# A change to a kernel

A Trainium2 kernel in raw Bass. Each change is traced through the code before it is run; then its result is given, and at the end why.

## The inputs

From the reference program:

~~~python
D_MODEL = 1024
BATCH = 1
SEQ = 512
DEPTH = 2
GRID_W = 64
CTX_LEN = 256
POOL_W = 256
POOL_WINDOWS = (2, 4, 8, 16)
POOL_GROUP = POOL_W // len(POOL_WINDOWS)
CONV_W = 256
CONV_K = 31
DIFF_W = 256
DIFF_HEADS = 4
DIFF_DH = DIFF_W // (2 * DIFF_HEADS)
NA_W = 256
NA_HEADS = 4
NA_DH = NA_W // NA_HEADS
NA_ROWS = 8
NA_COLS = 16
D_MIX = POOL_W + CONV_W + DIFF_W + NA_W
D_FF = 2816
N_MOD = 9
ROPE_BASE = 10000.0
EPS = 1e-6
LN_EPS = 1e-5
Q_BLOCK = 128
NEG_INF = -1e30
OFF_POOL = 0
OFF_CONV = OFF_POOL + POOL_W
OFF_DIFF = OFF_CONV + 2 * CONV_W
OFF_NA = OFF_DIFF + 3 * DIFF_W
D_IN = OFF_NA + 3 * NA_W
kernel_name = "hybrid_parallel_mixer_dit_block"
_drawn_inputs = setup_inputs
def setup_inputs(seed: int = 0) -> dict:
    key = jax.random.key(seed)
    ks = jax.random.split(key, 23)
    nrm = lambda k, shape, s: jax.random.normal(k, shape, jnp.float32) * s
    L, D = DEPTH, D_MODEL
    return {
        'x': nrm(ks[0], (BATCH, SEQ, D), 1.0),
        'c': nrm(ks[1], (BATCH, D), 1.0),
        'ctx': nrm(ks[2], (BATCH, CTX_LEN, D), 1.0),
        'c_ctx': nrm(ks[3], (D,), 1.0),
        'w_mod': nrm(ks[4], (L, D, N_MOD * D), 0.5 * D ** -0.5),
        'b_mod': nrm(ks[5], (L, N_MOD * D), 0.02),
        'g_norm': 1.0 + nrm(ks[6], (L, 3, D), 0.1),
        'ffn_in': nrm(ks[7], (L, 2, D, 2 * D_FF), D ** -0.5),
        'ffn_out': nrm(ks[8], (L, 2, D_FF, D), D_FF ** -0.5),
        'w_in': nrm(ks[9], (L, D, D_IN), D ** -0.5),
        'w_out': nrm(ks[10], (L, D_MIX, D), D_MIX ** -0.5),
        'pool_w': nrm(ks[11], (L, len(POOL_WINDOWS), POOL_GROUP, POOL_GROUP), POOL_GROUP ** -0.5),
        'pool_scale': 1.0 + nrm(ks[12], (L, POOL_W), 0.1),
        'conv_dw': nrm(ks[13], (L, CONV_K, CONV_W), CONV_K ** -0.5),
        'conv_dw_b': nrm(ks[14], (L, CONV_W), 0.02),
        'conv_ln_g': 1.0 + nrm(ks[15], (L, CONV_W), 0.1),
        'conv_ln_b': nrm(ks[16], (L, CONV_W), 0.02),
        'conv_pw': nrm(ks[17], (L, CONV_W, CONV_W), CONV_W ** -0.5),
        'conv_pw_b': nrm(ks[18], (L, CONV_W), 0.02),
        'diff_lambda': nrm(ks[19], (L, 4, DIFF_DH), 0.1),
        'diff_subln_g': 1.0 + nrm(ks[20], (L, 2 * DIFF_DH), 0.1),
        'na_rpb': nrm(ks[21], (L, NA_HEADS, 2 * NA_ROWS - 1, 2 * NA_COLS - 1), 0.1),
        'g_final': 1.0 + nrm(ks[22], (D,), 0.1),
    }
def setup_inputs(seed=0):
    import zlib
    import numpy as np
    out = dict(_drawn_inputs(seed))
    spreads = {}
    factors = {'pool_scale': 2.944,
     'conv_dw_b': 8.0,
     'conv_ln_g': 3.703,
     'conv_ln_b': 23.158,
     'conv_pw_b': 8.0,
     'diff_lambda': 5.851,
     'diff_subln_g': 3.66,
     'na_rpb': 45.157}
    for name, (base, spread) in spreads.items():
        noise = np.random.default_rng([zlib.crc32(name.encode()), seed]).standard_normal(out[name].shape)
        drawn = base * np.exp(spread * noise) if base else spread * noise
        out[name] = jnp.asarray(drawn.astype(out[name].dtype))
    for name, factor in factors.items():
        out[name] = (out[name] * factor).astype(out[name].dtype)
    return out
~~~

## The kernel

This version passes the check below. Parts that the changes do not touch are left out, as marked.

~~~python
import math
import numpy as np
import concourse.bass as bass
from concourse import mybir
F32 = mybir.dt.float32
F32R = mybir.dt.float32r
ALU = mybir.AluOpType
ACT = mybir.ActivationFunctionType
AX_X = mybir.AxisListType.X
P = 128
D = 1024
LAYERS = 2
LAT = 512
CTX = 256
TOK = LAT + CTX
DC = D // P
# ... lines 17 to 20 left out
GRID_W = 64
GRID_H = LAT // GRID_W
NA_COLS = 16
RPB_R = 15
RPB_C = 31
CONV_K = 31
HALO = CONV_K // 2
W = 256
WC = W // P
HEADS = 4
DH = 64
DIFF_DH = 32
EPS = 1e-6
# ... lines 34 to 40 stand in the diff
MOD_COLS = 256
MOD_BLOCKS = N_MOD * D // MOD_COLS
MOD_ALL = LAYERS * MOD_BLOCKS
MOD_STEPS = 2 * DC
MOD_FIRST = 2 * D // MOD_COLS
# ... lines 46 to 50 left out
POOL_LEN = PPAD + LAT + PPAD + CTX + PPAD
# ... lines 52 to 55 left out
        self.name, self.layer, self.half, self.group = name, layer, half, group
        self.pairs, self.kc, self.tokens, self.first = pairs, kc, tokens, first
        self.next_kc = 0
# ... lines 59 to 67 left out
    for layer in range(LAYERS):
        last = layer == LAYERS - 1
        for half in range(2):
# ... lines 71 to 78 left out
PHASES = plan_phases()
# ... lines 80 to 86 left out
MOD_PLAN = plan_mod_blocks()
# ... lines 88 to 110 left out
def z_segments(layer):
    if layer < LAYERS - 1:
# ... lines 113 to 115 left out
SEMAPHORES = [
    *(f"mod_first{b}" for b in range(MOD_FIRST)), "qk_hi", "qk_lo", "stacked0", "stacked1", "cond", "x_in", "first_step", "mod_rounded", "mod_parts",
    "inputs", "mixer_consts", "const_rows",
# ... lines 119 to 125 stand in the diff
    "pool_step", "pool_tables", "pool_d", "pool_mm", "pool_out", "mixer_weights", "blocks_zero",
    "v_turned", "v_ready0", "v_ready1", "band_raw", "band_step", "band_ready",
    "scores", "neg_max", "exp", "stat", "sums_inverted", "probs", "half_scaled", "turned", "probs_t", "pv", "head_out",
    "head_sq", "head_sum", "head_sqrt", "head_rstd", "head_norm", "final", "out_stored",
]
class Tally:
    def __init__(self, engine, sems):
        self.engine, self.sems, self.n = engine, sems, {}
    def wait(self, name, more=1):
        self.n[name] = self.n.get(name, 0) + more
        self.engine.wait_ge(self.sems[name], self.n[name])
    def skip(self, name, more=1):
        self.n[name] = self.n.get(name, 0) + more
# ... lines 139 to 141 left out
def trunk(nc, xT, cond, w_mod, b_mod, gains, g_final, w_up, w_down, w_in, w_out, pool_w, conv_pw,
          conv_vec, conv_taps, lam_in, subln, rpb, consts, rope, pool_inv, masks, out):
    sems = {name: nc.alloc_semaphore(name) for name in SEMAPHORES}
# ... lines 145 to 147 left out
        at = (at + 31) // 32 * 32 if at is not None else None
# ... lines 149 to 166 left out
    gain_f = place("gain_f", [P, DC])
# ... lines 168 to 170 left out
    gates = place("gates", [P, 2, DC])
    eps_t = place("eps_t", [P, 2])
    ones = place("ones", [P, P])
# ... lines 174 to 187 left out
    act_buf = place("act_buf", [P, TOK])
    hid_buf = place("hid_buf", [P, TOK])
    at_sq = cursor[0]
    sq = [place(f"sq{s}", [P, TOK]) for s in range(2)]
    at_rstd = cursor[0]
    rstd = place("rstd", [P, POOL_LEN])
    at_ssq = cursor[0]
    ssq = place("ssq", [P, TOK])
# ... lines 196 to 198 left out
    y_hi = place("y_hi", [P, DC, TOK], F32R)
    y_lo = place("y_lo", [P, DC, TOK], F32R)
# ... lines 201 to 209 left out
    o_final = place("o_final", [P, DC, LAT], at=at_y)
# ... lines 211 to 231 left out
    ps = nc.alloc_psum_tensor("ps", [P, 8 * 512], F32)
    slot = [ps[:, 0:1024], ps[:, 1024:2048]]
    turn = ps[:, 2048:3072]
    outs = ps[:, 3072:4096]
    mod_ps = ps[:, 3072:3080].rearrange("p (t c n) -> p t c n", t=2, c=2)
    mod_start_ps = ps[:, 3072:3072 + 4 * DC].rearrange("p (c t) -> p c t", t=2)
    slot_free = ["slot_free0", "slot_free1"]
# ... lines 239 to 246 stand in the diff
        return engine.Fori(a, b)
# ... lines 248 to 254 stand in the diff
        return sum(2 * len(attention_steps(n < LAYERS - 1)) for n in range(layer))
    def diff_scores(layer):
        return 2 * sum(s[0] == "diff" for s in attention_steps(layer < LAYERS - 1))
    def turned_before(layer):
        return sum(sum(len(s[2]) for s in attention_steps(n < LAYERS - 1)) for n in range(layer))
    with nc.Block() as block:
        @block.sync
        def _(sp):
            def load(dst, src, name="inputs"):
                sp.dma_start(dst, src).then_inc(sems[name], 16)
# ... lines 265 to 285 left out
                    sp.wait_ge(sems["split_lo"], 2 * i + (p.first + s - 1))
                sp.dma_start(raw[s][:, 0:p.kc, :], source(p, i, s)).then_inc(sems[raw_loaded[s]], 16)
            def stack_heads(layer):
                scored = scores_before(layer)
                per_head = diff_scores(layer) // HEADS
                for h in range(HEADS):
# ... lines 292 to 300 left out
                    for s in range(2):
# ... lines 302 to 304 left out
                        parts = {"q_hi": qk_hi[c][rows, 0:nq], "q_lo": qk_lo[rows, c, 0:nq],
                                 "k_hi": qk_hi[WC + c][rows, :], "k_lo": qk_lo[rows, WC + c, :]}
                        for tile, names in ((stacks[h][s], ("q_hi", "q_hi", "q_lo")), (stacks[h][2 + s], ("k_hi", "k_lo", "k_hi"))):
                            for r, name in enumerate(names):
                                src = parts[name]
                                n = nq if name[0] == "q" else TOK
                                sp.dma_start(tile[DIFF_DH * r:DIFF_DH * r + DIFF_DH, 0:n].bitcast(F32), src.bitcast(F32)).then_inc(sems[f"stacked{h % 2}"], 16)
            for p in PHASES:
# ... lines 313 to 315 left out
                if p.name == "mix_out":
                    for s in range(2):
                        fetch(p, 0, s)
                    stack_heads(p.layer)
                start = 1 if p is PHASES[0] or p.name == "mix_out" else 0
# ... lines 321 to 329 stand in the diff
            pool.memset(ones[:, :], 1.0).then_inc(sems["const_rows"], 1)
            pool.memset(eps_t[:, 0:1], EPS).then_inc(sems["const_rows"], 1)
            t.wait("const_rows", 2)
            pool.tensor_copy(one_r[:, :], ones[:, 0:2]).then_inc(sems["const_rows"], 1)
            pool.memset(eps_t[:, 1:2], LN_EPS).then_inc(sems["const_rows"], 1)
            def fetch_mod(b, wait=True):
                if wait:
                    pool.wait_ge(sems["mod_step"], MOD_STEPS * b - MOD_STEPS * MOD_FIRST)
                pool.dma_start(mod_raw[:, :, :], w_mod[b]).then_inc(sems["mod_raw"], 16)
            ones2 = ones[:, 0:1].rearrange("p (a b) -> p a b", a=1).to_broadcast([P, 2, MOD_COLS])
            def round_mod(b):
                pool.wait_ge(sems["mod_step"], MOD_STEPS * b - MOD_STEPS * (MOD_FIRST - 1))
                pool.tensor_tensor(mod_hi[:, :, :], mod_acc[:, :, :], ones2, ALU.mult).then_inc(sems["mod_rounded"], 1)
                pool.wait_ge(sems["mod_rounded"], b - (MOD_FIRST - 1))
                pool.tensor_tensor(mod_lo[:, :, :], mod_acc[:, :, :], mod_hi[:, :, :].bitcast(F32),
                                   ALU.subtract).then_inc(sems["mod_parts"], 1)
# ... lines 346 to 353 stand in the diff
                    a = DH * (g % 2)
                    pool.dma_start(pool_sb[a:a + DH, g // 2, a:a + DH], pool_w[layer, g]).then_inc(sems["mixer_weights"], 16)
                pool.dma_start(pw_sb[:, :, :], conv_pw[layer]).then_inc(sems["mixer_weights"], 16)
                pool.wait_ge(sems["y_lo"], y_count(layer, 1))
                for c, buf in enumerate((act_buf, hid_buf)):
                    pool.dma_start(buf[:, :], pool_inv[:, c, :]).then_inc(sems["pool_tables"], 16)
                t.wait("pool_tables", 32)
                def step(instruction):
                    instruction.then_inc(sems["pool_step"], 1)
                    t.wait("pool_step")
                parts = ((0, LAT, POOL_LAT0), (LAT, TOK, POOL_CTX0))[:1 if layer == LAYERS - 1 else 2]
# ... lines 365 to 413 left out
                for k, (kind, h, tiles, ctx, last) in enumerate(attention_steps(layer < LAYERS - 1)):
                    if kind == "na":
# ... lines 416 to 421 left out
                        elif na_step == 3:
# ... lines 423 to 425 left out
                    e = (k % 2) * 2 + 1
                    t.wait("sums_inverted")
# ... lines 428 to 445 stand in the diff
            def split_hi(p, i, s, ahead):
                kc = ahead
                if not kc:
                    return
                act.wait_ge(sems["unit_done"], 2 * i + (p.first + s + 1))
                act.wait_ge(sems[raw_loaded[s]], 16 * i + 16 * (p.first // 2 + 2))
                act.activation(w_hi[s][:, 0:kc, :], raw[s][:, 0:kc, :], ACT.Copy).then_inc(sems["split_hi"], 1)
            def square(src, s, tokens, wait_buffer):
# ... lines 454 to 477 stand in the diff
            for b in range(MOD_FIRST):
                act.dma_start(mod_start[:, b, :, :], w_mod[b]).then_inc(sems[f"mod_first{b}"], 16)
            t.wait("cond", 16)
            act.activation(cact[:, :, :], cvec[:, :, :], ACT.Silu).then_inc(sems["cond_silu"], 1)
            t.wait("x_in", 16)
            t.wait("const_rows", 4)
# ... lines 484 to 490 stand in the diff
                act.activation(w_hi[s][:, 0:DC, :], raw[s][:, 0:DC, :], ACT.Copy).then_inc(sems["split_hi"], 1)
            make_y(0, 0, TOK)
            def up(p, mods):
                n = p.tokens
                h0 = hidden[0]
                pair0 = p.first // 2
                def body(i, ahead):
                    act.wait_ge(sems["unit_done"], 2 * i + (p.first + 1))
                    act.activation(act_buf[:, 0:n], slot[0][:, 0:n], ACT.Silu).then_inc(sems["slot_free0"], 1)
                    split_hi(p, i, 0, ahead)
                    split_hi(p, i, 1, ahead)
                    act.wait_ge(sems["slot_free1"], i + (pair0 + 1))
                    act.activation(h_hi[:, i, 0:n], hid_buf[:, 0:n], ACT.Copy).then_inc(sems["hidden_hi"], 1)
                act.wait_ge(sems["y_lo"], y_made[0])
# ... lines 505 to 511 left out
            def down(p, mods, squares):
                n = p.tokens
                pair0 = p.first // 2
                s0 = ssq_made[0]
                def body(i, ahead):
                    for s in range(2):
                        split_hi(p, i, s, ahead)
                        if squares:
                            act.wait_ge(sems[slot_free[s]], i + (pair0 + 1))
# ... lines 521 to 533 stand in the diff
                        act.wait_ge(sems["unit_done"], 2 * i + (p.first + s + 1))
                        act.activation(z[:, 2 * i + s, 0:tokens], slot[s][:, 0:tokens], func).then_inc(sems[slot_free[s]], 1)
                        split_hi(p, i, s, ahead)
                for a, b, tokens in z_segments(p.layer):
                    func = ACT.Sigmoid if a == CONV_G // 2 else ACT.Copy
                    if b - a == 1:
                        body(a, tokens, func, p.kc if b < p.pairs else p.next_kc)
# ... lines 541 to 543 left out
            def mixer(layer):
# ... lines 545 to 642 left out
                for m in range(DC):
                    act.activation(y_hi[:, m, 0:n], mixed[m][:, 0:n], ACT.Copy).then_inc(sems["y_hi"], 1)
                y_made[0] += DC
            for p, (b0, mods) in zip(PHASES, MOD_PLAN):
                if p.name == "up":
                    up(p, mods)
# ... lines 649 to 666 stand in the diff
            y_made, ssq_made, squares_made, hidden = [0], [0], [0], [0]
            def split_lo(p, i, s, ahead):
                kc = ahead
                if not kc:
                    return
                dve.wait_ge(sems["split_hi"], 2 * i + (p.first + s + 3))
                dve.tensor_tensor(w_lo[s][:, 0:kc, :], raw[s][:, 0:kc, :], w_hi[s][:, 0:kc, :].bitcast(F32),
                                  ALU.subtract).then_inc(sems["split_lo"], 1)
            def mod_block(b):
                dve.wait_ge(sems["mod_raw"], 16 * b - 16 * (MOD_FIRST - 1))
                if not isinstance(b, int) or b > MOD_FIRST:
                    dve.wait_ge(sems["mod_sum"], b - (MOD_FIRST - 1))
                for k in range(DC):
                    for tok in range(2):
                        c = cact[:, tok, k:k + 1]
                        if k:
                            dve.wait_ge(sems["mod_step"], MOD_STEPS * b + (2 * k + tok - 1 - MOD_STEPS * MOD_FIRST))
                        if k == 0:
                            ins = dve.tensor_scalar(mod_acc[:, tok, :], mod_raw[:, k, :], c, None, ALU.mult)
                        else:
                            ins = dve.scalar_tensor_tensor(mod_acc[:, tok, :], mod_raw[:, k, :], c, mod_acc[:, tok, :],
                                                           ALU.mult, ALU.add)
                        ins.then_inc(sems["mod_step"], 1)
            def mod_finish(b):
                dve.wait_ge(sems["mod_sum"], b - (MOD_FIRST - 2))
                dve.tensor_tensor(mod_vec[:, :, bass.ds(2 * b, 2)], mod_ps[:, :, :, 0],
                                  mod_bias[:, :, bass.ds(2 * b, 2)].to_broadcast([P, 2, 2]),
                                  ALU.add).then_inc(sems["mod_vec"], 1)
            def add_squares(m_first, s, tokens, made):
                if m_first:
                    dve.tensor_copy(ssq[:, 0:tokens], sq[s][:, 0:tokens]).then_inc(sems["sum_squares"], 1)
# ... lines 698 to 729 stand in the diff
                h0 = hidden[0]
                def body(i, ahead, with_mod):
                    if with_mod:
                        mod_block(b0 + i)
                    split_lo(p, i, 0, ahead)
                    dve.wait_ge(sems["unit_done"], 2 * i + (p.first + 2))
                    dve.wait_ge(sems["slot_free0"], i + (pair0 + 1))
                    if h0 or not isinstance(i, int) or i:
                        dve.wait_ge(sems["hidden_lo"], i + h0)
                    else:
                        dve.wait_ge(sems["y_lo"], y_made[0])
                    dve.tensor_tensor(hid_buf[:, 0:n], act_buf[:, 0:n], slot[1][:, 0:n], ALU.mult).then_inc(sems["slot_free1"], 1)
                    split_lo(p, i, 1, ahead)
                    dve.wait_ge(sems["hidden_hi"], i + (h0 + 1))
                    dve.tensor_tensor(h_lo[:, i, 0:n], hid_buf[:, 0:n], h_hi[:, i, 0:n].bitcast(F32), ALU.subtract).then_inc(sems["hidden_lo"], 1)
                    if with_mod:
                        mod_finish(b0 + i)
# ... lines 747 to 753 left out
            def down(p, b0, mods, squares, gate):
                n = p.tokens
                s0, q0 = ssq_made[0], squares_made[0]
                mods_ready(p.layer, gate)
                a = mod_chunk(p.layer, gate)
                if p.group == 0:
# ... lines 760 to 766 stand in the diff
                        dve.wait_ge(sems["unit_done"], 2 * i + (p.first + s + 1))
                        for k, (lo, hi) in kinds(n):
                            ins = dve.scalar_tensor_tensor(x[:, 2 * i + s, lo:hi], slot[s][:, lo:hi],
                                                           gates[:, k, bass.ds(2 * i + s, 1)], x[:, 2 * i + s, lo:hi],
# ... lines 771 to 790 stand in the diff
                taps = [0]
                with_ctx = layer < LAYERS - 1
                conv_out = CONV_OUT if with_ctx else LAT
                def convolve(n):
                    for _ in range(n):
# ... lines 796 to 798 left out
                        src = conv_u[:, c, k:k + conv_out]
# ... lines 800 to 943 left out
                    dve.tensor_tensor(y_lo[:, m, 0:n], mixed[m][:, 0:n], y_hi[:, m, 0:n].bitcast(F32), ALU.subtract).then_inc(sems["y_lo"], 1)
                y_made[0] += DC
            t.wait("cond_silu")
            def first_sums(blocks):
                for j in blocks:
                    dve.wait_ge(sems[f"mod_first{2 * j + 1}"], 16)
                    for k in range(DC):
                        for tok in range(2):
                            src, c = mod_start[:, 2 * j + 1, k, :], cact[:, tok, k:k + 1]
# ... lines 953 to 961 left out
            for m in range(DC - 1):
                dve.wait_ge(sems["square"], m + 1)
                add_squares(m == 0, m % 2, TOK, m)
# ... lines 965 to 971 stand in the diff
                dve.wait_ge(sems["split_hi"], s + 1)
                dve.tensor_tensor(w_lo[s][:, 0:DC, :], raw[s][:, 0:DC, :], w_hi[s][:, 0:DC, :].bitcast(F32), ALU.subtract).then_inc(sems["split_lo"], 1)
            dve.wait_ge(sems["mod_sum"], 1)
# ... lines 975 to 1013 stand in the diff
                    for c in range(MOD_COLS // P):
                        for part in (mod_hi, mod_lo):
# ... lines 1016 to 1029 stand in the diff
                def body(i, first, with_mod, tokens):
                    def unit_ready(s):
# ... lines 1032 to 1046 stand in the diff
                    parts = [(a, b, False, tokens) for a, b, tokens in z_segments(p.layer)]
# ... lines 1048 to 1054 stand in the diff
                            body(i, False, with_mod, tokens)
            def mixer(layer):
                with_ctx = layer < LAYERS - 1
                n = TOK if with_ctx else LAT
                pairs_done = unit_pairs(layer, "mix_in") + Z_UNITS // 2
                for s in range(2):
                    pe.wait_ge(sems[slot_free[s]], pairs_done)
                for k in range(TOK // P):
                    if k >= 2:
                        t.wait(("v_ready0", "v_ready1")[k % 2])
                    for c in range(2 * WC):
                        src = z[:, (DIFF_V, DIFF_V + 1, NA_V, NA_V + 1)[c], P * k:P * k + P]
                        mm = pe.transpose(turn[:, 512 * (k % 2) + P * c:512 * (k % 2) + P * c + P], src, ident[:, :])
# ... lines 1068 to 1140 left out
                for k in range(len(steps) + 3):
# ... lines 1142 to 1161 left out
                    if pv_from is not None and pv_from <= k < pv_from + spread[heads]:
# ... lines 1163 to 1172 left out
                        for key, of_ctx in products[share * (k - pv_from):share * (k - pv_from + 1)]:
                            if of_ctx:
                                n_key = key - LAT // P
                                mm = pe.matmul(outs[rows, LAT:TOK], v_sb[:, key, col:col + DH], ctx_probs[heads % 2][:, n_key, :],
                                               start=(n_key == 0), stop=(key == TOK // P - 1))
                            else:
                                mm = pe.matmul(outs[rows, 0:LAT], v_sb[:, key, col:col + DH], probs_t[:, heads % 2, key, :],
# ... lines 1180 to 1189 left out
                t.skip("exp", 2)
                pe.wait_ge(sems["exp"], t.n["exp"])
            t.wait("cond_silu")
# ... lines 1193 to 1199 stand in the diff
                        mm = pe.matmul(mod_start_ps[:, MOD_COLS // P * b + c, :], mod_start[:, b, k, P * c:P * c + P],
                                       cact[:, :, k], start=(k == 0), stop=(k == DC - 1))
            t.wait("inputs", 16 * 11)
            for j in range(MOD_FIRST // 2):
                pe.wait_ge(sems["first_step"], MOD_STEPS * (j + 1))
                for tok in range(2):
                    for c in range(MOD_COLS // P):
# ... lines 1207 to 1231 stand in the diff
def _weight_units(w, groups=1):
    rows, cols = w.shape
    return w.reshape(groups, rows // groups // P, P, cols // P, P).transpose(0, 3, 2, 1, 4)
def _constants():
    pairsum = np.kron(np.eye(2), np.ones((DH, DH))).astype(np.float32)
# ... lines 1237 to 1246 left out
    scale = np.float32(DIFF_DH ** -0.5)
# ... lines 1248 to 1255 left out
    c0 = np.clip(q - NA_COLS // 2, 0, GRID_W - NA_COLS)[:, None]
# ... lines 1257 to 1263 left out
    tokens = np.concatenate([x[0], ctx[0]], 0)
# ... lines 1265 to 1268 left out
    bias = _feature_major(b_mod.reshape(-1))
# ... lines 1270 to 1301 left out
~~~

## The check

Each version is built for the chip and then run in the instruction-level simulator with its race detector on. The run must end, and the outputs must be finite and agree with the reference within bounds. A version can fail by a data race, a semaphore race, a deadlock, NaN or inf, wrong values, a read of memory that it has not written, or a refusal by the build. The simulator fills memory that was never written with NaN and refuses most reads of bytes that still belong to an earlier tile.

## Change 1, to the kernel above

~~~diff
--- before.py
+++ after.py
@@ -34,7 +34,7 @@
 LN_EPS = 1e-5
 POOL_WINDOWS = (2, 4, 8, 16)
 RPB_PAD = 64
-LAG = 3
+LAG = (3, 5)
 CONV_A, CONV_G, POOL_U, DIFF_Q, DIFF_K, DIFF_V, NA_Q, NA_K, NA_V = range(0, 18, 2)
 Z_UNITS = 18
 Z_COLUMNS = [W, 2 * W, 0, 3 * W, 4 * W, 5 * W, 6 * W, 7 * W, 8 * W]
@@ -119,7 +119,7 @@
     "raw_loaded0", "raw_loaded1", "split_hi", "split_lo", "unit_done", "slot_free0", "slot_free1",
     "mod_raw", "mod_sum", "mod_vec", "cond_silu", "mod_step",
     "hidden_hi", "hidden_lo", "square", "sum_squares", "norm_sum", "norm_sqrt", "rstd",
-    "normed", "affine", "y_hi", "y_lo", "scale_ready", "gates_ready",
+    "early_done", "updated", "normed0", "normed1", "affine", "y_hi", "y_lo", "scale_ready", "gates_ready",
     "rope_tables", "rope_step", "rope_done", "lam_in", "lam_exp", "lam_step", "lam_ready",
     "zeros", "conv_u", "conv_acc", "conv_mean", "conv_cent", "conv_sq", "conv_var", "conv_sqrt",
     "conv_rstd", "conv_norm", "conv_act", "conv_pw", "conv_out",
@@ -239,8 +239,16 @@
     raw_loaded = ["raw_loaded0", "raw_loaded1"]
     def spans(tokens):
         return ((0, LAT), (LAT, TOK)) if tokens == TOK else ((0, LAT),)
+    def halves(tokens):
+        return ((0, LAT, 0), (LAT, TOK, 1)) if tokens == TOK else ((0, LAT // 2, 0), (LAT // 2, LAT, 0))
     def kinds(tokens):
         return tuple(enumerate(spans(tokens)))
+    def next_norm(p):
+        if p.name == "mix_out":
+            return p.layer, 2
+        if p.half == 0:
+            return p.layer, 1
+        return (p.layer + 1, 0) if p.layer + 1 < LAYERS else None
     def mod_chunk(layer, i):
         return (layer * N_MOD + i) * DC
     def loop(engine, a, b):
@@ -248,7 +256,7 @@
     def lam_init(layer):
         return 0.8 - 0.6 * math.exp(-0.3 * layer)
     def y_count(layer, norm):
-        return DC * (4 * layer + norm + 1)
+        return 7 * DC * layer + 2 * DC * (norm + 1)
     def unit_pairs(layer, name):
         return next(p.first // 2 for p in PHASES if p.layer == layer and p.name == name)
     def scores_before(layer):
@@ -321,9 +329,10 @@
                 with loop(sp, start, p.pairs) as i:
                     for s in range(2):
                         fetch(p, i, s)
-            sp.wait_ge(sems["final"], DC)
-            sp.dma_start(out, o_final[:, :, :]).then_inc(sems["out_stored"], 16)
-            sp.wait_ge(sems["out_stored"], 16)
+            for half, (a, b, _) in enumerate(halves(LAT)):
+                sp.wait_ge(sems["final"], DC * (half + 1))
+                sp.dma_start(out[:, :, a:b], o_final[:, :, a:b]).then_inc(sems["out_stored"], 16)
+            sp.wait_ge(sems["out_stored"], 32)
         @block.gpsimd
         def _(pool):
             t = Tally(pool, sems)
@@ -346,8 +355,7 @@
             def mixer(layer, mods_before):
                 pool.wait_ge(sems["mod_step"], MOD_STEPS * (mods_before - MOD_FIRST))
                 pool.dma_start(rope_t[:, :, :], rope).then_inc(sems["rope_tables"], 16)
-                t.n["norm_sum"] = 1 + 3 * layer
-                t.wait("norm_sum")
+                pool.wait_ge(sems["norm_sum"], 2 * (2 + 3 * layer))
                 pool.memset(pool_sb[:, :, :], 0.0).then_inc(sems["blocks_zero"], 1)
                 t.wait("blocks_zero")
                 for g in range(4):
@@ -428,18 +436,35 @@
                     factor = nrsum[:, e - 1:e] if kind == "diff" else rsum[:, e:e + 1]
                     factor = factor.to_broadcast([P, keys.stop - keys.start])
                     pool.tensor_tensor(e_sb[:, e, keys], e_sb[:, e, keys], factor, ALU.mult).then_inc(sems["half_scaled"], 1)
-            for p, (b0, n) in zip(PHASES, MOD_PLAN):
+            def normalize(tokens):
+                a, b, _ = halves(tokens)[1]
+                norms[0] += 1
+                pool.wait_ge(sems["rstd"], 2 * norms[0])
+                for m in range(DC):
+                    if m >= 2:
+                        pool.wait_ge(sems["affine"], 2 * DC * (norms[0] - 1) + DC + m - 1)
+                    pool.tensor_tensor(sq[m % 2][:, a:b], x[:, m, a:b], rstd[:, a:b], ALU.mult).then_inc(sems["normed1"], 1)
+            norms = [0]
+            fetch_mod(MOD_FIRST, wait=False)
+            normalize(TOK)
+            fetched = MOD_FIRST + 1
+            for n_phase, (p, (b0, n)) in enumerate(zip(PHASES, MOD_PLAN)):
                 if p.name == "mix_in":
                     mixer(p.layer, b0)
                     pool.wait_ge(sems["rope_done"], p.layer + 1)
-                if b0 == MOD_FIRST:
-                    fetch_mod(b0, wait=False)
+                if n and b0 < fetched:
                     round_mod(b0)
                     b0, n = b0 + 1, n - 1
                 if n:
                     with loop(pool, b0, b0 + n) as b:
                         fetch_mod(b)
                         round_mod(b)
+                if p.name == "mix_out" or p.name == "down" and p.group == 1:
+                    if n_phase + 1 < len(PHASES) and MOD_PLAN[n_phase + 1][1]:
+                        fetch_mod(MOD_PLAN[n_phase + 1][0])
+                        fetched = MOD_PLAN[n_phase + 1][0] + 1
+                    if n_phase + 1 < len(PHASES):
+                        normalize(p.tokens)
         @block.scalar
         def _(act):
             t = Tally(act, sems)
@@ -454,24 +479,28 @@
                 if wait_buffer is not None:
                     act.wait_ge(sems["sum_squares"], wait_buffer)
                 act.activation(sq[s][:, 0:tokens], src, ACT.Square).then_inc(sems["square"], 1)
-            def norm_tail(tokens):
+            def root(tokens, half):
+                a, b, _ = halves(tokens)[half]
                 t.wait("norm_sum")
-                act.activation(rstd[:, 0:tokens], turn[:, 0:tokens], ACT.Sqrt, bias=eps_t[:, 0:1], scale=1.0 / D).then_inc(sems["norm_sqrt"], 1)
-            def make_y(layer, norm, tokens):
+                act.activation(rstd[:, a:b], turn[:, LAT * half:LAT * half + b - a], ACT.Sqrt, bias=eps_t[:, 0:1], scale=1.0 / D).then_inc(sems["norm_sqrt"], 1)
+            def make_y(layer, norm, tokens, after=None):
                 t.wait("scale_ready")
                 shift = mod_chunk(layer, 3 * norm)
-                for m in range(DC):
-                    buf = (act_buf, hid_buf)[m % 2]
-                    t.wait("normed")
-                    if m >= 2:
-                        act.wait_ge(sems["y_lo"], y_made[0] + m - 1)
-                    for k, (a, b) in kinds(tokens):
+                for half, (a, b, k) in enumerate(halves(tokens)):
+                    for m in range(DC):
+                        buf = (act_buf, hid_buf)[m % 2]
+                        t.wait(f"normed{half}")
+                        if m >= 2:
+                            act.wait_ge(sems["y_lo"], y_made[0] + half * DC + m - 1)
                         act.activation(buf[:, a:b], sq[m % 2][:, a:b], ACT.Identity,
                                        bias=mod_vec[:, k, shift + m:shift + m + 1],
                                        scale=scale1[:, k, m:m + 1]).then_inc(sems["affine"], 1)
-                    t.wait("affine", len(kinds(tokens)))
-                    act.activation(y_hi[:, m, 0:tokens], buf[:, 0:tokens], ACT.Copy).then_inc(sems["y_hi"], 1)
-                y_made[0] += DC
+                        t.wait("affine")
+                        if half == 0:
+                            act.activation(y_hi[:, m, a:b], buf[:, a:b], ACT.Copy).then_inc(sems["y_hi"], 1)
+                            if after:
+                                after(m)
+                y_made[0] += 2 * DC
             y_made = [0]
             ssq_made = [0]
             hidden = [0]
@@ -484,7 +513,8 @@
             for m in range(DC):
                 square(x[:, m, :], m % 2, TOK, m - 1 if m >= 2 else None)
             ssq_made[0] += DC - 1
-            norm_tail(TOK)
+            root(TOK, 0)
+            root(TOK, 1)
             t.wait("inputs", 16 * 11)
             for s in range(2):
                 act.wait_ge(sems[raw_loaded[s]], 16)
@@ -521,13 +551,38 @@
                             start = isinstance(i, int) and i == 0
                             square(x[:, 2 * i + s, 0:n], s, n, None if start else 2 * i + (s0 + s - 1))
                 for a, b, _ in segments(p.pairs, mods):
+                    if squares and b == p.pairs:
+                        continue
                     if b - a == 1:
                         body(a, p.kc if b < p.pairs else p.next_kc)
                     else:
                         with loop(act, a, b) as i:
                             body(i, p.kc)
-                if squares:
-                    ssq_made[0] += DC - 1
+            def down_last(p, norm):
+                i, s0 = p.pairs - 1, ssq_made[0]
+                (a0, b0, _), (a1, b1, _) = halves(p.tokens)
+                for s in range(2):
+                    t.wait("updated")
+                    act.wait_ge(sems["sum_squares"], s0 + 2 * i + s - 1)
+                    act.activation(sq[s][:, a0:b0], x[:, 2 * i + s, a0:b0], ACT.Square).then_inc(sems["square"], 1)
+                root(p.tokens, 0)
+                def second_square(s):
+                    act.wait_ge(sems[slot_free[s]], p.first // 2 + i + 1)
+                    act.activation(sq[s][:, a1:b1], x[:, 2 * i + s, a1:b1], ACT.Square).then_inc(sems["square"], 1)
+                split_hi(p, i, 0, p.next_kc)
+                second_square(0)
+                if norm is None:
+                    second_square(1)
+                    root(p.tokens, 1)
+                    return
+                def after(m):
+                    if m == 0:
+                        second_square(1)
+                        split_hi(p, i, 1, p.next_kc)
+                    if m == 3:
+                        root(p.tokens, 1)
+                make_y(*norm, p.tokens, after)
+                ssq_made[0] += DC
             def mix_in(p):
                 def body(i, tokens, func, ahead):
                     for s in range(2):
@@ -649,18 +704,13 @@
                 elif p.name == "down":
                     down(p, mods, squares=p.group == 1)
                     if p.group == 1:
-                        norm_tail(p.tokens)
-                        if p.half == 0:
-                            make_y(p.layer, 1, TOK)
-                        elif p.layer + 1 < LAYERS:
-                            make_y(p.layer + 1, 0, TOK)
+                        down_last(p, next_norm(p))
                 elif p.name == "mix_in":
                     mix_in(p)
                     mixer(p.layer)
                 else:
                     down(p, 0, squares=True)
-                    norm_tail(p.tokens)
-                    make_y(p.layer, 2, p.tokens)
+                    down_last(p, next_norm(p))
         @block.vector
         def _(dve):
             t = Tally(dve, sems)
@@ -698,32 +748,43 @@
                 else:
                     dve.wait_ge(sems["sum_squares"], made)
                     dve.tensor_tensor(ssq[:, 0:tokens], ssq[:, 0:tokens], sq[s][:, 0:tokens], ALU.add).then_inc(sems["sum_squares"], 1)
-            def norm_tail(tokens):
+            def invert_root(tokens, half):
+                a, b, _ = halves(tokens)[half]
                 t.wait("norm_sqrt")
-                dve.reciprocal(rstd[:, 0:tokens], rstd[:, 0:tokens]).then_inc(sems["rstd"], 1)
+                dve.reciprocal(rstd[:, a:b], rstd[:, a:b]).then_inc(sems["rstd"], 1)
                 t.wait("rstd")
             def mods_ready(layer, i):
                 dve.wait_ge(sems["mod_vec"], (mod_chunk(layer, i) + DC) // 2)
-            def make_y(layer, norm, tokens):
+            def make_scale(layer, norm):
                 mods_ready(layer, 3 * norm + 1)
                 a = mod_chunk(layer, 3 * norm + 1)
                 for tok in range(2):
                     ins = dve.scalar_tensor_tensor(scale1[:, tok, :], mod_vec[:, tok, a:a + DC], 1.0,
                                                    gain[:, 3 * layer + norm, :], ALU.add, ALU.mult)
                 ins.then_inc(sems["scale_ready"], 1)
-                parts = len(kinds(tokens))
+            def make_y(tokens, after=None):
+                (a0, b0, _), (a1, b1, _) = halves(tokens)
                 for m in range(DC + 1):
                     if m < DC:
                         if m >= 2:
-                            t.wait("affine", parts)
-                        dve.tensor_tensor(sq[m % 2][:, 0:tokens], x[:, m, 0:tokens], rstd[:, 0:tokens], ALU.mult).then_inc(sems["normed"], 1)
+                            t.wait("affine")
+                        dve.tensor_tensor(sq[m % 2][:, a0:b0], x[:, m, a0:b0], rstd[:, a0:b0], ALU.mult).then_inc(sems["normed0"], 1)
                     if m:
                         t.wait("y_hi")
                         buf = (act_buf, hid_buf)[(m - 1) % 2]
-                        dve.tensor_tensor(y_lo[:, m - 1, 0:tokens], buf[:, 0:tokens], y_hi[:, m - 1, 0:tokens].bitcast(F32),
+                        dve.tensor_tensor(y_lo[:, m - 1, a0:b0], buf[:, a0:b0], y_hi[:, m - 1, a0:b0].bitcast(F32),
                                           ALU.subtract).then_inc(sems["y_lo"], 1)
-                t.skip("affine", 2 * parts)
-                y_made[0] += DC
+                    if after:
+                        after(m)
+                t.skip("affine", 2)
+                for m in range(DC):
+                    t.wait("affine")
+                    buf = (act_buf, hid_buf)[m % 2]
+                    dve.tensor_copy(y_hi[:, m, a1:b1], buf[:, a1:b1]).then_inc(sems["y_hi"], 1)
+                    t.wait("y_hi")
+                    dve.tensor_tensor(y_lo[:, m, a1:b1], buf[:, a1:b1], y_hi[:, m, a1:b1].bitcast(F32),
+                                      ALU.subtract).then_inc(sems["y_lo"], 1)
+                y_made[0] += 2 * DC
             def up(p, b0, mods):
                 n = p.tokens
                 pair0 = p.first // 2
@@ -760,7 +821,7 @@
                     dve.tensor_scalar(gates[:, :, :], mod_vec[:, :, a:a + DC], 1.0 if p.name == "mix_out" else 0.5, None,
                                       ALU.mult).then_inc(sems["gates_ready"], 1)
                     t.wait("gates_ready")
-                def body(i, ahead, with_mod, first, last):
+                def body(i, ahead, with_mod, first):
                     if with_mod:
                         mod_block(b0 + i)
                     for s in range(2):
@@ -771,20 +832,67 @@
                                                            ALU.mult, ALU.add)
                         ins.then_inc(sems[slot_free[s]], 1)
                         split_lo(p, i, s, ahead)
-                        if squares and not (last and s == 1):
+                        if squares:
                             dve.wait_ge(sems["square"], 2 * i + (q0 + s + 1))
                             add_squares(first and s == 0, s, n, 2 * i + (s0 + s))
                     if with_mod:
                         mod_finish(b0 + i)
                 for lo_i, hi_i, with_mod in segments(p.pairs, mods):
+                    if squares and hi_i == p.pairs:
+                        continue
                     if hi_i - lo_i == 1:
-                        body(lo_i, p.kc if hi_i < p.pairs else p.next_kc, with_mod, lo_i == 0, hi_i == p.pairs)
+                        body(lo_i, p.kc if hi_i < p.pairs else p.next_kc, with_mod, lo_i == 0)
                     else:
                         with loop(dve, lo_i, hi_i) as i:
-                            body(i, p.kc, with_mod, False, False)
-                if squares:
-                    ssq_made[0] += DC - 1
-                    squares_made[0] += DC
+                            body(i, p.kc, with_mod, False)
+            def down_last(p, b0, mods, norm):
+                i, s0, q0 = p.pairs - 1, ssq_made[0], squares_made[0]
+                parts = halves(p.tokens)
+                with_mod = mods >= p.pairs
+                if with_mod:
+                    mod_block(b0 + i)
+                def update(s, half):
+                    lo, hi, k = parts[half]
+                    m = 2 * i + s
+                    at = LAT * half
+                    return dve.scalar_tensor_tensor(x[:, m, lo:hi], slot[s][:, at:at + hi - lo], gates[:, k, m:m + 1], x[:, m, lo:hi],
+                                                    ALU.mult, ALU.add)
+                def add_square(half):
+                    lo, hi, _ = parts[half]
+                    dve.wait_ge(sems["square"], q0 + 2 * i + 1 + 2 * half)
+                    dve.wait_ge(sems["sum_squares"], s0 + 2 * i + half)
+                    dve.tensor_tensor(ssq[:, lo:hi], ssq[:, lo:hi], sq[0][:, lo:hi], ALU.add).then_inc(sems["sum_squares"], 1)
+                def second_update(s):
+                    dve.wait_ge(sems["unit_done"], 2 * i + p.first + s + 1)
+                    update(s, 1).then_inc(sems[slot_free[s]], 1)
+                for s in range(2):
+                    t.wait("early_done")
+                    update(s, 0).then_inc(sems["updated"], 1)
+                add_square(0)
+                if with_mod:
+                    mod_finish(b0 + i)
+                if norm:
+                    make_scale(*norm)
+                invert_root(p.tokens, 0)
+                ssq_made[0] += DC
+                squares_made[0] += DC + 2
+                if norm is None:
+                    second_update(0)
+                    second_update(1)
+                    add_square(1)
+                    return
+                def after(m):
+                    if m == 0:
+                        second_update(0)
+                        split_lo(p, i, 0, p.next_kc)
+                    if m == 1:
+                        second_update(1)
+                        add_square(1)
+                    if m == 2:
+                        split_lo(p, i, 1, p.next_kc)
+                    if m == 4:
+                        invert_root(p.tokens, 1)
+                make_y(p.tokens, after)
             def mix_in(p):
                 layer = p.layer
                 t.n["zeros"] = layer
@@ -965,7 +1073,8 @@
             ssq_made[0] += DC - 1
             squares_made[0] += DC
             first_sums(range(1, 2))
-            norm_tail(TOK)
+            invert_root(TOK, 0)
+            invert_root(TOK, 1)
             first_sums(range(2, MOD_FIRST // 2))
             dve.wait_ge(sems["inputs"], 16 * 11)
             for s in range(2):
@@ -975,39 +1084,37 @@
             for tok in range(2):
                 dve.tensor_tensor(mod_vec[:, tok, 0:2 * DC], mod_start_ps[:, :, tok], mod_bias[:, 0, 0:2 * DC],
                                   ALU.add).then_inc(sems["mod_vec"], MOD_FIRST // 2)
-            make_y(0, 0, TOK)
+            make_scale(0, 0)
+            make_y(TOK)
             for p, (b0, mods) in zip(PHASES, MOD_PLAN):
                 if p.name == "up":
                     up(p, b0, mods)
                 elif p.name == "down":
                     down(p, b0, mods, squares=p.group == 1, gate=2 if p.half == 0 else 8)
                     if p.group == 1:
-                        norm_tail(p.tokens)
-                        if p.half == 0:
-                            make_y(p.layer, 1, TOK)
-                        elif p.layer + 1 < LAYERS:
-                            make_y(p.layer + 1, 0, TOK)
+                        down_last(p, b0, mods, next_norm(p))
                 elif p.name == "mix_in":
                     mix_in(p)
                     mixer(p.layer)
                 else:
                     down(p, 0, 0, squares=True, gate=5)
-                    norm_tail(p.tokens)
-                    make_y(p.layer, 2, p.tokens)
-            for m in range(DC):
-                dve.scalar_tensor_tensor(o_final[:, m, :], x[:, m, 0:LAT], gain_f[:, m:m + 1], rstd[:, 0:LAT],
-                                         ALU.mult, ALU.mult).then_inc(sems["final"], 1)
+                    down_last(p, 0, 0, next_norm(p))
+            for half, (a, b, _) in enumerate(halves(LAT)):
+                if half:
+                    invert_root(LAT, 1)
+                for m in range(DC):
+                    dve.scalar_tensor_tensor(o_final[:, m, a:b], x[:, m, a:b], gain_f[:, m:m + 1], rstd[:, a:b],
+                                             ALU.mult, ALU.mult).then_inc(sems["final"], 1)
         @block.tensor
         def _(pe):
             t = Tally(pe, sems)
             y_made, hidden, ssq_made, squares_made = [0], [0], [0], [0]
-            def product(s, k, kc, rhs_hi, rhs_lo, tokens):
+            def product(s, k, kc, rhs_hi, rhs_lo, ranges):
                 for n, (w, r) in enumerate(((w_hi, rhs_hi), (w_lo, rhs_hi), (w_hi, rhs_lo))):
-                    for a, b in spans(tokens):
-                        mm = pe.matmul(slot[s][:, a:b], w[s][:, k, :], r[:, k, a:b],
+                    for a, b, at in ranges:
+                        mm = pe.matmul(slot[s][:, at:at + b - a], w[s][:, k, :], r[:, k, a:b],
                                        start=(k == 0 and n == 0), stop=(k == kc - 1 and n == 2))
-                if k == kc - 1:
-                    mm.then_inc(sems["unit_done"], 1)
+                return mm
             def mod_reduce(b):
                 pe.wait_ge(sems["mod_parts"], b - (MOD_FIRST - 1))
                 for tok in range(2):
@@ -1016,14 +1123,33 @@
                             mm = pe.matmul(mod_ps[:, tok, c, :], part[:, tok, P * c:P * c + P], one_r[:, :],
                                            start=(part is mod_hi), stop=(part is mod_lo))
                 mm.then_inc(sems["mod_sum"], 1)
-            def norm_reduce(tokens):
-                ssq_made[0] += DC - 1
-                squares_made[0] += DC
+            def norm_reduce(tokens, half):
+                a, b, _ = halves(tokens)[half]
                 for src, last in ((ssq, False), (sq[1], True)):
                     pe.wait_ge(sems["square" if last else "sum_squares"], (squares_made if last else ssq_made)[0])
-                    for a, b in spans(tokens):
-                        mm = pe.matmul(turn[:, a:b], ones[:, :], src[:, a:b], start=not last, stop=last)
+                    mm = pe.matmul(turn[:, LAT * half:LAT * half + b - a], ones[:, :], src[:, a:b], start=not last, stop=last)
                 mm.then_inc(sems["norm_sum"], 1)
+            def run_last(p, b0, with_mod, rhs_hi, rhs_lo):
+                i = p.pairs - 1
+                (a0, c0, _), (a1, c1, _) = halves(p.tokens)
+                for s in range(2):
+                    pe.wait_ge(sems["split_lo"], 2 * i + p.first + s + 1)
+                    pe.wait_ge(sems[slot_free[s]], p.first // 2 + i)
+                    for k in range(p.kc):
+                        mm = product(s, k, p.kc, rhs_hi, rhs_lo, [(a0, c0, 0)])
+                    mm.then_inc(sems["early_done"], 1)
+                if with_mod:
+                    mod_reduce(b0 + i)
+                for s in range(2):
+                    for k in range(p.kc):
+                        if s == 0 and k == p.kc // 2:
+                            ssq_made[0] += DC - 1
+                            squares_made[0] += DC
+                            norm_reduce(p.tokens, 0)
+                        mm = product(s, k, p.kc, rhs_hi, rhs_lo, [(a1, c1, LAT)])
+                    mm.then_inc(sems["unit_done"], 1)
+                ssq_made[0] += 1
+                squares_made[0] += 2
             def run(p, b0, mods, rhs_hi, rhs_lo, ready, made):
                 pair0 = p.first // 2
                 follows_norm = p.name == "mix_in" or p.name == "up" and p.group == 0
@@ -1032,15 +1158,30 @@
                         pe.wait_ge(sems["split_lo"], 2 * i + (p.first + s + 1))
                         if pair0 or not first:
                             pe.wait_ge(sems[slot_free[s]], i + pair0)
-                    lag = LAG if first and follows_norm else p.kc
-                    for step in range(lag + p.kc):
-                        for s, k in ((0, step), (1, step - lag)):
-                            if 0 <= k < p.kc:
-                                if k == 0:
-                                    unit_ready(s)
+                    if first and follows_norm:
+                        parts = [h for h in halves(p.tokens) if h[1] <= tokens]
+                        for half, (a, b, _) in enumerate(parts):
+                            for step in range(LAG[half] + p.kc):
+                                if half == 0 and step == 3 and pair0:
+                                    norm_reduce(p.tokens, 1)
+                                for s, k in ((0, step), (1, step - LAG[half])):
+                                    if 0 <= k < p.kc:
+                                        if k == 0 and half == 0:
+                                            unit_ready(s)
+                                        if s == 0:
+                                            pe.wait_ge(sems[ready], made + half * DC + k + 1)
+                                        mm = product(s, k, p.kc, rhs_hi, rhs_lo, [(a, b, a)])
+                                        if k == p.kc - 1 and half == len(parts) - 1:
+                                            mm.then_inc(sems["unit_done"], 1)
+                        pe.wait_ge(sems[ready], made + 2 * DC)
+                    else:
+                        for s in range(2):
+                            unit_ready(s)
+                            for k in range(p.kc):
                                 if first and s == 0:
                                     pe.wait_ge(sems[ready], made + k + 1)
-                                product(s, k, p.kc, rhs_hi, rhs_lo, tokens)
+                                mm = product(s, k, p.kc, rhs_hi, rhs_lo, [(a, b, a) for a, b in spans(tokens)])
+                            mm.then_inc(sems["unit_done"], 1)
                     if with_mod:
                         mod_reduce(b0 + i)
                 if p.name == "mix_in":
@@ -1048,7 +1189,9 @@
                 else:
                     parts = [(a, b, with_mod, p.tokens) for a, b, with_mod in segments(p.pairs, mods)]
                 for a, b, with_mod, tokens in parts:
-                    if b - a == 1:
+                    if b == p.pairs and (p.name == "mix_out" or p.name == "down" and p.group == 1):
+                        run_last(p, b0, with_mod, rhs_hi, rhs_lo)
+                    elif b - a == 1:
                         body(a, a == 0, with_mod, tokens)
                     else:
                         with loop(pe, a, b) as i:
@@ -1193,7 +1336,10 @@
             for b in range(0, MOD_FIRST, 2):
                 if b == MOD_FIRST // 2:
                     t.wait("const_rows", 4)
-                    norm_reduce(TOK)
+                    ssq_made[0] += DC - 1
+                    squares_made[0] += DC
+                    norm_reduce(TOK, 0)
+                    norm_reduce(TOK, 1)
                 pe.wait_ge(sems[f"mod_first{b}"], 16)
                 for c in range(MOD_COLS // P):
                     for k in range(DC):
@@ -1207,25 +1353,24 @@
                         mm = pe.matmul(mod_start_ps[:, MOD_COLS // P * (2 * j + 1) + c, tok:tok + 1],
                                        mod_start_acc[:, j, tok, P * c:P * c + P], ones[:, 0:1], start=True, stop=True)
             mm.then_inc(sems["mod_sum"], 1)
-            y_made[0] += DC
+            y_made[0] += 2 * DC
             for p, (b0, mods) in zip(PHASES, MOD_PLAN):
                 if p.name in ("up", "mix_in", "mix_out"):
                     if p.name != "up" or p.group == 0:
-                        made = y_made[0] - DC
+                        made = y_made[0] - (DC if p.name == "mix_out" else 2 * DC)
                     run(p, b0, mods, y_hi, y_lo, "y_lo", made)
                     if p.name == "mix_in":
                         mixer(p.layer)
                         y_made[0] += DC
                     if p.name == "mix_out":
-                        norm_reduce(p.tokens)
-                        y_made[0] += DC
+                        y_made[0] += 2 * DC
                     if p.name == "up":
                         hidden[0] += p.pairs
                 else:
                     run(p, b0, mods, h_hi, h_lo, "hidden_lo", hidden[0] - FG)
                     if p.group == 1:
-                        norm_reduce(p.tokens)
-                        y_made[0] += DC
+                        y_made[0] += 2 * DC
+            norm_reduce(LAT, 1)
 def _feature_major(a):
     a = a.reshape(a.shape[:-1] + (-1, P))
     return np.ascontiguousarray(np.moveaxis(a, -1, 0))
~~~

### Trace

1. Hunks in order.
- `LAG` becomes `(3, 5)`. Semaphores `early_done`, `updated`, `normed0`, `normed1` replace `normed`.
- `halves`, `next_norm` and `y_count` set the column ranges and the `y_lo` totals.
- Sync stores `out` in two DMAs.
- Pool waits `norm_sum` at `2 * (2 + 3 * layer)`, gains `normalize` (writes `sq` second halves) and prefetches `mod_raw`.
- Scalar gets `root` (reads `turn` per half), a two-half `make_y`, and `down_last`.
- Vector gets `invert_root`, `make_scale`, a two-half `make_y`, `down_last`, and a split final.
- Tensor gets `product` with ranges, `norm_reduce(tokens, half)`, `run_last`, and a two-half first unit.

2. Ranges and banks. `halves(768)` is 0–512 and 512–768; `halves(512)` is 0–256 and 256–512. In `run_last` the second pass writes `slot[s][:, at:at + b - a]` with `at=LAT`, column 512, the slot's second bank, for either token count. Vector's `update(s, 0)` reads the first bank meanwhile, so there is no bank conflict. `turn` uses column `LAT * half`, so `root` on half 0 and `norm_reduce` of half 1 use different banks.

3. In the first unit after a norm the second half goes to `at=a`, which is 256 for 512 tokens: the same bank as half 0. Does its `start` hurt half 0? The `half` loop is outermost, so both slots' half-0 groups are finished. The Trainium skill's PSUM page says `first_mm` clears bits, not data. Half 0 receives no further matmul, so its sums stay.

4. Square counts, with 4 pairs.
- The bodies for i=0..2 give 6 `square` and 6 `sum_squares`.
- `down_last` adds 2 squares and 1 sum: 8 and 7. Tensor waits `DC` and `DC - 1` for half 0.
- Half 1 adds 2 and 1: 10 and 8. `run_last` adds `+= 1` and `+= 2`; Vector adds `DC` and `DC + 2`; Scalar adds `DC`.
- `add_square(1)` waits `square` at q0+9 and `sum_squares` at s0+7, both reachable.

All engines agree.

5. Reuse of `sq`. Scalar's half-0 squares wait `s0 + 2*i + s - 1`: s0+5 and s0+6, exactly the sums that last read `sq[0]` and `sq[1]`. Vector overwrites half 0 only after `norm_sqrt`, hence after Tensor read it. Pool overwrites half 1 after `rstd >= 2 * norms`, which follows half 1's reduction. For m ≥ 2 it waits `affine` at DC+m-1, the half-1 affine of m-2. The `affine` increments are 16 per norm; Vector waits 6, skips 2, waits 8. Closed.

6. Can Scalar, Vector, Tensor and Pool wait in a ring around `down_last`?
- Scalar: two squares, `root(0)`, `split_hi` 0, `second_square(0)`, then `make_y`.
- Vector: two updates, `invert_root(0)`, `normed0` for 0, `second_update(0)`, `split_lo` 0, `normed0` for 1, then `y_hi` 0.
- Scalar's `second_square(0)` needs only `second_update(0)`; that needs Tensor's slot-0 second pass, whose interposed `norm_reduce(…, 0)` needs only the early squares and Vector's `add_square(0)`, which itself waits for the first of them.
- Scalar's `after(0)` needs `slot_free1`. Vector reaches `second_update(1)` in `after(1)` once `y_hi` 0 exists, which is before Scalar's `after(0)`.
- `split_lo` 1 in `after(2)` follows Scalar's `split_hi` 1.

No ring so far.

7. Tensor enters the next phase: steps 0..2 need `y_lo` 0..2; step 3 calls `norm_reduce(p.tokens, 1)`. Scalar's `root(1)` follows `y_hi` 3, which needs `y_lo` 0..1 only. Vector's `invert_root(1)` comes in `after(4)`, after `y_lo` 3. Step 3 therefore needs nothing later than itself. The second slot starts at step 3 too, after the reduction, and its `split_lo` came in `after(2)`. The first phase has `pair0` 0, and its two reductions were issued during the start. Closed.

8. `y_lo` counts: norms add 16, the mixer 8. Tensor's `made` is 0, then 16 for `mix_in`; after the mixer 40 in all, so 32 for `mix_out`; then 40, and 56 for layer 1. `y_count(layer, 1)` is 32 and 88: both halves finished before Pool loads `act_buf`. `norm_sum` at 4 and 10 likewise covers both halves.

9. `mix_out` reads `y_hi` and `y_lo`, and `down_last` begins writing them early. Is that a race? Vector and Scalar write columns `a0:b0` only after both `early_done` increments, through squares and root. Tensor's remaining pass reads `a1:c1`, disjoint bytes in every row. Half-1 writes depend on `rstd` half 1, which depends on both `unit_done`. The overlap is ordered where it touches.

10. Weights and slots: `w_hi[s]` is rewritten only after `unit_done`, now given after the second pass. The next unit waits `slot_free`, given by the second update; the first update is older through `updated`, the square and the `norm_sqrt` wait. `x` of pairs 6 and 7 is covered by the same chain.

11. `y_hi` half 1 is written by Vector's `tensor_copy` from F32 to an F32R tile, a rounding copy of the form Pool already uses for `one_r`. Vector waits `y_hi`, then subtracts. Scalar has issued all 8 of its increments before Vector begins half 1, and its next `y_hi` increment comes after the next phase starts, so no two producers compete for a value. `act_buf` half 1 is reused at m ≥ 2 after `y_lo` at DC+m-1.

12. Pool: `normalize` uses `tensor_tensor` on SBUF operands only, which is legal. At the start it waits `rstd` 2, which needs no rounded block. `fetch_mod` of the next block waits for all earlier `mod_step`, so `mod_raw` is free. `fetched` then routes the next phase to `round_mod` without a second fetch. `mix_in` takes no blocks in Vector's code, so the rope load meets no prefetch; after `mix_out`, Pool has passed `rope_done`.

13. Mod block of the last pair: Vector runs `mod_block`, Pool rounds, Tensor reduces after the early passes, and `mod_finish` precedes `make_scale`. `scale1` is rewritten after all the previous norm's `affine`. No cycle.

14. End: with `norm is None` Scalar does both squares and `root(1)`, and Tensor's trailing `norm_reduce(LAT, 1)` feeds it. Vector writes half 0 of `o_final`, inverts, then half 1. Sync waits 8 and 16, then 32 for two DMAs. The last `down` reads `h`, not `y`.

15. Left out: `plan_phases`, `segments` and the placements. The change needs the last segment to be one pair and `mix_in` to carry 768 tokens. The old `b - a == 1` branch choosing `next_kc` fits the first, and the filter `h[1] <= tokens` fits the second.

16. No fault was found. The riskiest access is the early write of `y_hi` under `mix_out`'s last pass; `[(a1, c1, LAT)]` after both `early_done` increments closes it. The forecast is a pass, with the residual risk in the lines left out.

Verdict before the run: it passes the check (chance of passing: 80 in 100).

### Result

The version passed the check.

## Why change 1 passed

A near version failed with a data race:

~~~text
PsumBankConflict: PSUM bank conflict (core 0): PE WRITE(ps) and the earlier DVE READ(ps) both use PSUM bank 0, partitions 0-31, and nothing orders them: the earlier instruction is DVE instruction #2383 and engine PE is only synchronized with DVE instructions through #2381.
[cut]
~~~

From that version to this one (the hunks that bear on the fault; 5 others are left out):

~~~diff
--- before.py
+++ after.py
@@ -855,5 +855,6 @@
                     lo, hi, k = parts[half]
                     m = 2 * i + s
-                    return dve.scalar_tensor_tensor(x[:, m, lo:hi], slot[s][:, lo:hi], gates[:, k, m:m + 1], x[:, m, lo:hi],
+                    at = LAT * half
+                    return dve.scalar_tensor_tensor(x[:, m, lo:hi], slot[s][:, at:at + hi - lo], gates[:, k, m:m + 1], x[:, m, lo:hi],
                                                     ALU.mult, ALU.add)
                 def add_square(half):
@@ -1111,6 +1112,6 @@
             def product(s, k, kc, rhs_hi, rhs_lo, ranges):
                 for n, (w, r) in enumerate(((w_hi, rhs_hi), (w_lo, rhs_hi), (w_hi, rhs_lo))):
-                    for a, b in ranges:
-                        mm = pe.matmul(slot[s][:, a:b], w[s][:, k, :], r[:, k, a:b],
+                    for a, b, at in ranges:
+                        mm = pe.matmul(slot[s][:, at:at + b - a], w[s][:, k, :], r[:, k, a:b],
                                        start=(k == 0 and n == 0), stop=(k == kc - 1 and n == 2))
                 return mm
@@ -1146,5 +1147,5 @@
                             squares_made[0] += DC
                             norm_reduce(p.tokens, 0)
-                        mm = product(s, k, p.kc, rhs_hi, rhs_lo, [(a1, c1)])
+                        mm = product(s, k, p.kc, rhs_hi, rhs_lo, [(a1, c1, LAT)])
                     mm.then_inc(sems["unit_done"], 1)
                 ssq_made[0] += 1
~~~

The place most likely to break is `run_last` in a 512-token phase. `halves(512)` gives columns 0–256 and 256–512, which share one PSUM bank. In `run_last`, Tensor starts its second pass on slot 0 straight after its early passes. Vector, released by `early_done`, reads that slot in `update(s, 0)` meanwhile. Tensor waits for nothing from Vector until `norm_reduce(p.tokens, 0)` at `k == p.kc // 2`, so the first second-pass matmuls are unordered against that read.

This version passes `[(a1, c1, LAT)]`, and `product` writes `slot[s][:, at:at + b - a]`. The second half therefore lands at column 512, in the slot's other bank. `update` reads it back with `at = LAT * half`.

The near version used `(a1, c1)` and `slot[s][:, a:b]`, so the second half sat in the same bank as the first. Its message names a PE write and DVE read #2383 in bank 0, the first bank of `slot[0]`, with PE synchronized only through #2381. The pair is likely `update(0, 0)` and a second-pass matmul; the message does not name the lines. The deciding rule is in the Trainium skill's PSUM page: two engines on one bank and quadrant collide even at disjoint columns. The message agrees. With 768 tokens, columns 512–768 were already in another bank.

On a chip. No chip run of this version is shown, and a pass in the simulator leaves that open.

The trace in hindsight. The forecast was right. Step 2 decided it: it put the second pass at column 512 "for either token count" and noted that Vector reads the first bank meanwhile. Step 3 rightly separated the first unit after a norm, where both halves of 512 tokens share a bank but no other engine reads it until `unit_done`.

Step 10 is false in "`x` of pairs 6 and 7": with 4 pairs, 0 to 3, these are chunks 6 and 7, both of pair 3. The ordering it gives still holds. The counts in steps 4, 5 and 8 recompute as stated. Step 15 rested on left-out lines (`plan_phases`, `segments`), and the pass settles those in the simulator.

To carry over. When a PSUM result is split so that one engine reads a half while Tensor fills the other, compute the bank of each half for every token count. Disjoint columns in one bank and quadrant still collide unless a wait orders them.
